# A change to a kernel

A Trainium2 kernel in raw Bass. Each change is traced through the code before it is run; then its result is given, and at the end why.

## The inputs

From the reference program:

~~~python
D_MODEL = 2048
BATCH = 1
SEQ = 256
DEPTH = 1
CHUNK = 64
MIX_WIDTH = D_MODEL
RET_HEADS = 4
RET_DIM = MIX_WIDTH // 2 // RET_HEADS
RET_WIDTH = RET_HEADS * RET_DIM
ATT_Q_HEADS = 16
ATT_KV_HEADS = 2
ATT_GROUP = ATT_Q_HEADS // ATT_KV_HEADS
ATT_DIM = (MIX_WIDTH - RET_WIDTH) // ATT_Q_HEADS
ATT_WIDTH = ATT_Q_HEADS * ATT_DIM
ATT_KV_WIDTH = ATT_KV_HEADS * ATT_DIM
WINDOW = 128
WINDOW_CHUNKS = WINDOW // CHUNK
D_FF = 5632
CONV_WIDTH = 3
RET_ROT_BASE = 10000.0
EPS = 1e-6
IN_WIDTH = 4 * RET_WIDTH + ATT_WIDTH + 2 * ATT_KV_WIDTH
N_MOD = 6
kernel_name = "hybrid_retention_swa_convglu_adaln"
_drawn_inputs = setup_inputs
def setup_inputs(seed: int = 0) -> dict:
    key = jax.random.key(seed)
    ks = jax.random.split(key, 20)
    f32 = jnp.float32
    n = lambda k, shape, s: jax.random.normal(k, shape, f32) * s
    return {
        "x": n(ks[0], (BATCH, SEQ, D_MODEL), 1.0),
        "c": n(ks[1], (BATCH, D_MODEL), 1.0),
        "w_ada": n(ks[2], (DEPTH, D_MODEL, N_MOD * D_MODEL), 0.5 * D_MODEL ** -0.5),
        "b_ada": n(ks[3], (DEPTH, N_MOD * D_MODEL), 0.02),
        "g_mix": 1.0 + n(ks[4], (DEPTH, D_MODEL), 0.05),
        "w_in": n(ks[5], (DEPTH, D_MODEL, IN_WIDTH), D_MODEL ** -0.5),
        "b_in": n(ks[6], (DEPTH, IN_WIDTH), 0.02),
        "sinks": n(ks[7], (DEPTH, ATT_Q_HEADS), 1.0),
        "w_out": n(ks[8], (DEPTH, MIX_WIDTH, D_MODEL), MIX_WIDTH ** -0.5),
        "g_ffn": 1.0 + n(ks[9], (DEPTH, D_MODEL), 0.05),
        "w_up": n(ks[10], (DEPTH, D_MODEL, 2 * D_FF), D_MODEL ** -0.5),
        "w_conv": n(ks[11], (DEPTH, CONV_WIDTH, D_FF), CONV_WIDTH ** -0.5),
        "b_conv": n(ks[12], (DEPTH, D_FF), 0.02),
        "w_down": n(ks[13], (DEPTH, D_FF, D_MODEL), D_FF ** -0.5),
        "w_final_ada": n(ks[14], (D_MODEL, 2 * D_MODEL), 0.5 * D_MODEL ** -0.5),
        "b_final_ada": n(ks[15], (2 * D_MODEL,), 0.02),
        "g_final": 1.0 + n(ks[16], (D_MODEL,), 0.05),
    }
def setup_inputs(seed=0):
    import zlib
    import numpy as np
    out = dict(_drawn_inputs(seed))
    spreads = {}
    factors = {'g_mix': 4.289, 'b_in': 6.597, 'sinks': 8.0, 'g_ffn': 3.695, 'b_conv': 8.0}
    for name, (base, spread) in spreads.items():
        noise = np.random.default_rng([zlib.crc32(name.encode()), seed]).standard_normal(out[name].shape)
        drawn = base * np.exp(spread * noise) if base else spread * noise
        out[name] = __import__('jax').numpy.asarray(drawn.astype(out[name].dtype))
    for name, factor in factors.items():
        out[name] = (out[name] * factor).astype(out[name].dtype)
    return out
~~~

## The kernel

This version passes the check below. Parts that the changes do not touch are left out, as marked.

~~~python
from contextlib import ExitStack
import numpy as np
import concourse.bass as bass
from concourse import mybir
F32 = mybir.dt.float32
F32R = mybir.dt.float32r
ALU = mybir.AluOpType
ACT = mybir.ActivationFunctionType
P = 128
D, S, FF = 2048, 256, 5632
CHUNK = 64
KT = D // P
TT = S // P
RH, RD = 4, 256
AH, AKV, AD = 16, 2, 64
FT = FF // P
EPS = 1e-6
GW = 1024
RING = 4
# ... lines 20 to 28 left out
HEAD_BANK = (5, 6, 7, 4)
UG = FF // (GW // 2)
STEP_DN = STEP_UP + UG * KT
STEPS = STEP_DN + 2 * FT
LOOP = 8
# ... lines 34 to 39 stand in the diff
    with ctx:
        def sb(name, shape, dt=F32):
            return ctx.enter_context(nc.sbuf_tensor(name, shape, dt))
        def sem(name):
            return ctx.enter_context(nc.semaphore(name))
# ... lines 45 to 54 left out
        ident = sb("ident", [P, P])
        ones = sb("ones", [P, P])
        c_act = sb("c_act", [P, KT])
        c_pad = sb("c_pad", [P, KT, 32])
# ... lines 59 to 67 left out
        smx = sb("smx", [P, 6, 16])
        aqT = arena[:, 0:2048].rearrange("p (i s) -> p i s", s=S)
        k2 = arena[:, 2048:2560].rearrange("p (i s) -> p i s", s=S)
        av = arena[:, 2560:2816].rearrange("p (t d) -> p t d", d=P)
        cs = arena[:, 2816:3328].rearrange("p (i s) -> p i s", s=S)
        p0 = arena[:, 3328:4352].rearrange("p (h k) -> p h k", k=P)
        p1 = arena[:, 4352:6400].rearrange("p (h k) -> p h k", k=S)
# ... lines 75 to 83 left out
        avT = arena[:, 11520:11520 + S]
# ... lines 85 to 94 left out
        ps = ctx.enter_context(nc.psum_tensor("ps", [P, 8, 512], F32))
# ... lines 96 to 105 left out
        ada_in = [sem(f"ada_in{i}") for i in range(2 * RING)]
        bias_in = sem("bias_in")
        hi_ready = sem("hi_ready")
        lo_ready = sem("lo_ready")
        step_done = sem("step_done")
# ... lines 111 to 116 stand in the diff
        cact_ready = sem("cact_ready")
        ones_ready = sem("ones_ready")
# ... lines 119 to 128 left out
        aq_ready = sem("aq_ready")
        k2_ready = sem("k2_ready")
        vt_ps = sem("vt_ps")
        av_ready = sem("av_ready")
# ... lines 133 to 135 left out
        sc_ps = sem("sc_ps")
        sc_done = sem("sc_done")
        nm_ready = sem("nm_ready")
        exp_done = sem("exp_done")
        esink = sem("esink")
        p_norm = sem("p_norm")
# ... lines 142 to 144 left out
        att_ready = sem("att_ready")
# ... lines 146 to 175 left out
        dve_link = sem("dve_link")
# ... lines 177 to 180 left out
            return raw[:, raw_slot(step), step % 2 * GW:(step % 2 + 1) * GW]
        def raw_value(step):
# ... lines 183 to 198 stand in the diff
            return job % 4 if job < JOB_GT2 else (job - JOB_GT2) % 4
# ... lines 200 to 205 stand in the diff
        def _(sp):
            def load(chunk, src, k=2):
# ... lines 208 to 214 left out
            sp.dma_start(ident[:, :], eye[:, :]).then_inc(rows_in, 16)
# ... lines 216 to 230 left out
            for step in range(STEP_RQB):
                job, i = divmod(step, FRONT)
                sp.wait_ge(ada_in[i], 16 * (2 * job + 2))
# ... lines 234 to 288 left out
            sp.dma_start(g_fin, g_final.rearrange("(a n) -> a n", a=1).broadcast_to([P, D])).then_inc(gfin_in, 16)
# ... lines 290 to 298 left out
        def _(pool):
# ... lines 300 to 302 left out
            def column(job):
                if job < JOB_SH2:
                    return job * 512
                part = {JOB_SH2: 3 * D, JOB_SC2: 4 * D, JOB_GT1: 2 * D, JOB_GT2: 5 * D, JOB_FSC: D, JOB_FSH: 0}
                return part[job - job % 2] + (job % 2) * GW
            def start_acc(job):
                a, col = acc[:, acc_of(job), :], column(job)
                before = [j for j in range(job) if acc_of(j) == acc_of(job)]
                if before and before[-1] < JOB_GT1:
                    pool.wait_ge(ada_red, before[-1] + 1)
                elif before:
# ... lines 314 to 323 stand in the diff
                    pool.dma_start(a[0:1, :], b_final_ada[col:col + GW].rearrange("(a n) -> a n", a=1)).then_inc(bias_in, 16)
            def load_unit(job, k, slot):
                col, dst = column(job), ada_of_slot(slot).rearrange("p (a n) -> p a n", a=1)
                if job < JOB_SH2:
                    src = ada_2k[:, bass.ds(k, 1), :, col:col + 512]
                    dst = dst.rearrange("p a (s n) -> p a s n", s=2)
                else:
                    src = (ada_k if job < JOB_FSC else fin_k)[:, bass.ds(k, 1), col:col + GW]
                pool.dma_start(dst, src).then_inc(ada_in[slot], 16)
            def eight_units(job, turn):
                for i in range(2 * RING):
                    if i % 2 == 0 and (job or turn):
                        pool.wait_ge(ada_pe, turn * RING + (PAIRS * job - RING + i // 2 + 1))
# ... lines 337 to 347 stand in the diff
            nc.gpsimd.memset(pick[:, :], 0.0).then_inc(ones_ready, 1)
            pool.wait_ge(ones_ready, 2)
            for j in range(4):
                nc.gpsimd.memset(pick[32 * j:32 * (j + 1), j % 2:j % 2 + 1], 1.0).then_inc(ones_ready, 1)
            pool.wait_ge(ones_ready, 6)
# ... lines 353 to 374 stand in the diff
                act.wait_ge(raw_in[raw_slot(step)], raw_value(step))
                if step >= RING:
                    act.wait_ge(step_done, step - RING + 1)
                nc.scalar.activation(whi[:, step % RING, :], raw_of(step), ACT.Copy).then_inc(hi_ready, 1)
            def hi_turn(i, step0, steps):
# ... lines 380 to 382 left out
                nc.scalar.activation(whi[:, i % RING, :], raw_of(step0 + i),
                                     ACT.Copy).then_inc(hi_ready, 1)
# ... lines 385 to 387 left out
            def modulate(k, kind, src, tmp_base, h_base):
                if k >= 2:
                    act.wait_ge(hlo_ready, h_base + k - 1)
                nc.scalar.activation(mod_tmp[:, k % 2, :], src, ACT.Identity, scale=mod_col[:, kind, k:k + 1],
                                     bias=mod_col[:, kind + 1, k:k + 1]).then_inc(tmp_ready, 1)
                act.wait_ge(tmp_ready, tmp_base + k + 1)
                nc.scalar.activation(hhi[:, k, :], mod_tmp[:, k % 2, :], ACT.Copy).then_inc(hhi_ready, 1)
# ... lines 395 to 402 left out
            nc.scalar.activation(c_pad[:, :, 0], c_act[:, :], ACT.Copy).then_inc(cact_ready, 1)
# ... lines 404 to 417 left out
            for job in range(4):
                act.wait_ge(mod_ready, job + 1)
# ... lines 420 to 422 left out
            def queries():
                act.wait_ge(step_done, AQ_STEPS[-1] + 1)
                for i in range(8):
                    nc.scalar.activation(aqT[:, i, :], ps[:, i // 2, (i % 2) * S:(i % 2 + 1) * S], ACT.Identity,
                                         bias=conv_col2[:, 2 * FT + i:2 * FT + i + 1]).then_inc(aq_ready, 1)
# ... lines 428 to 433 left out
            def key_heads():
                act.wait_ge(step_done, STEP_RQB)
                for head in range(AKV):
                    src = slice(AD * head, AD * (head + 1))
                    for half in range(2):
                        nc.scalar.activation(k2[AD * half:AD * (half + 1), head, :], ps[src, 4, 0:S], ACT.Identity,
                                             bias=conv_col2[src, 2 * FT + 8:2 * FT + 9]).then_inc(k2_ready, 1)
                nc.scalar.activation(avT, ps[:, 4, S:2 * S], ACT.Identity,
                                     bias=conv_col2[:, 2 * FT + 9:2 * FT + 10]).then_inc(k2_ready, 1)
            def exps(batch, part):
                act.wait_ge(nm_ready, 2 * batch + 2)
                for i in range(8 * part, 8 * part + 8):
                    pt = (p0, p1)[i % 2][:, i // 2, :]
                    nc.scalar.activation(pt, pt, ACT.Exp, bias=smx[:, 2, i:i + 1], scale=AD ** -0.5,
# ... lines 448 to 456 stand in the diff
                if n >= 2:
                    act.wait_ge(pt_used, n - 1)
                nc.scalar.activation(pT[:, h % 2, :], ps[:, h % 2, 0:320], ACT.Copy).then_inc(pt_done, 1)
# ... lines 460 to 467 left out
            def mix_hi(b):
                act.wait_ge(mixt_ps, b + 1)
                nc.scalar.activation(hhi[:, 2 * b:2 * b + 2, :].rearrange("p k s -> p (k s)"), ps[:, 4 + b, :],
                                     ACT.Copy).then_inc(hhi_ready, 1)
            for p in range(STEP_WO0 - STEP_RQB):
# ... lines 473 to 475 left out
                elif p == 2:
                    key_heads()
                elif p == 3:
                    retention_in(RQA_STEPS[-1] + 1, qT, 0, rq_raw, range(2))
                elif p == 10:
                    retention_in(STEP_RK, qT, 0, rq_raw, range(2, RH))
                elif p in (11, 12):
                    exps(0, p - 11)
                elif p == 26:
# ... lines 485 to 490 stand in the diff
                    probs_out(0, p - 16)
# ... lines 492 to 499 left out
                if 51 <= p < 55:
                    i = p - 51
                    act.wait_ge(att_ready, 2 * i + 2)
# ... lines 503 to 597 left out
        def _(dve):
            links = [0]
            def link(ins):
                links[0] += 1
                ins.then_inc(dve_link, 1)
                dve.wait_ge(dve_link, links[0])
# ... lines 604 to 611 left out
            def ada_row(a, w, c_col):
                nc.vector.scalar_tensor_tensor(a, w, c_col, a, ALU.mult, ALU.add).then_inc(ada_acc, 1)
            def ada(job, k):
# ... lines 615 to 637 stand in the diff
                        ins = nc.vector.tensor_copy(dst, src)
# ... lines 639 to 645 stand in the diff
            def h_lo(k, base):
                dve.wait_ge(hhi_ready, base + k + 1)
                return nc.vector.tensor_tensor(hlo[:, k, :], mod_tmp[:, k % 2, :], hhi[:, k, :],
                                               ALU.subtract).then_inc(hlo_ready, 1)
            def rstd_of(dst, src, n):
                link(nc.vector.tensor_scalar(dst, src, 1.0 / n, EPS, ALU.mult, ALU.add))
                nc.vector.reciprocal(dst, dst).then_inc(var_ready, 1)
            dve.wait_ge(ssq_ready, 2)
            rstd_of(rstd[:, 0:2], ssq[:, 0:2], D)
            dve.wait_ge(rstd_ready, 1)
            for t in range(TT):
                nc.vector.tensor_scalar(xn1[:, t, :], xb[:, t, :], rstd[:, t:t + 1], None, ALU.mult).then_inc(xn_ready, 1)
# ... lines 658 to 663 left out
            for dst, col, count in ((g_col[:, :, :].rearrange("p i k -> p (i k)"), 0, 2 * KT), (conv_col[:, :], 32, 2 * FT),
                                    (conv_col2[:, :], 128, 2 * FT + 10),
                                    (rqk_col[:, :, :].rearrange("p e h -> p (e h)"), 256, 16)):
# ... lines 667 to 673 stand in the diff
                pe_rows(job)
                mod_cols(job, 7, 8 * job)
# ... lines 676 to 679 left out
                    if job == 3 and i > 3:
                        unit(i - 4)
# ... lines 682 to 688 stand in the diff
                if i == 0:
                    dve.wait_ge(raw_done, 2 * RH)
# ... lines 691 to 693 left out
                    ins = nc.vector.tensor_tensor(rot_tmp[:, 0], od, sin, ALU.mult)
                elif i == 1:
                    ins = nc.vector.tensor_tensor(rot_tmp[:, 1], ev, sin, ALU.mult)
                elif i == 2:
                    dve.wait_ge(rot_done, n + 2)
                    ins = nc.vector.tensor_tensor(ev, ev, cos, ALU.mult)
                elif i == 3:
                    ins = nc.vector.tensor_tensor(od, od, cos, ALU.mult)
                elif i == 4:
                    dve.wait_ge(rot_done, n + 3)
                    ins = nc.vector.tensor_tensor(ev, ev, rot_tmp[:, 0], ALU.subtract)
                else:
                    dve.wait_ge(rot_done, n + 4)
                    ins = nc.vector.tensor_tensor(od, od, rot_tmp[:, 1], ALU.add)
# ... lines 708 to 716 stand in the diff
                sk = sink_b[:, 8 * batch:8 * batch + 8].rearrange("p (h a) -> p h a", a=1).broadcast_to([P, 8, 2])
                def pair(r):
                    return smx[:, r, :].rearrange("p (h a) -> p h a", a=2)
# ... lines 720 to 740 stand in the diff
            for p in range(STEP_WO0 - STEP_RQB):
# ... lines 742 to 754 stand in the diff
                    for i in range(3 * (p - 25), min(3 * (p - 24), 16)):
                        scores_out(1, i)
                    if p == 30:
# ... lines 758 to 771 stand in the diff
                    t = p - 42
                    for b in range(2):
                        nc.vector.tensor_tensor(v_sb[:, t, b * 512:(b + 1) * 512], ps[:, 4 + 2 * t + b, :],
                                                gate[:, b * 512:(b + 1) * 512], ALU.add).then_inc(v_ready, 1)
                elif p in (47, 49, 51, 53):
# ... lines 777 to 779 left out
                    nc.vector.tensor_tensor(sT[:, h, :], ps[:, 4 + h, 0:384], dec[:, h, :], ALU.mult).then_inc(st_ready, 1)
                if 52 <= p < 56:
                    att_lo(p - 52)
                for _ in range(units_at(p)):
                    unit(units)
                    units += 1
            for i in range(KT):
                lo(STEP_WO0 + i)
                if i == 2:
                    dve.wait_ge(step_done, STEP_WO0)
                    for n in range(4):
                        t, b = n // 2, n % 2
                        nc.vector.tensor_tensor(g_sb[:, t, b * 512:(b + 1) * 512], ps[:, n, :],
                                                gate[:, GW + b * 512:GW + (b + 1) * 512], ALU.add).then_inc(g_raw, 1)
# ... lines 794 to 796 left out
                elif i in (5, 6):
                    dve.wait_ge(rstd_ready, 2)
                    dve.wait_ge(g_ready, 2)
                    for n in range(4 * (i - 5), 4 * (i - 5) + 4):
                        h, t = n // 2, n % 2
                        g = g_sb[:, t, h * RD:(h + 1) * RD]
                        nc.vector.scalar_tensor_tensor(g, ps[:, 4 + h, t * RD:(t + 1) * RD], rstd[:, n:n + 1], g,
                                                       ALU.mult, ALU.mult).then_inc(mix_ready, 1)
# ... lines 805 to 810 left out
                for _ in range(units_at(STEP_WO0 - STEP_RQB + i)):
                    unit(units)
                    units += 1
            def residual(n, bank0, part, gt_base, res_tmp):
                t, b = (n % 4) // 2, 2 * (n // 4) + n % 2
                dve.wait_ge(gt_ready, gt_base + b + 1)
                link(nc.vector.tensor_tensor(res_tmp, ps[:, bank0 + n % 4, :], gate[:, b * 512:(b + 1) * 512], ALU.mult))
                xs = xb[:, t, b * 512:(b + 1) * 512]
                nc.vector.tensor_tensor(xs, xs, res_tmp, ALU.add).then_inc(part, 1)
                dve.wait_ge(part, n + 1)
            dve.wait_ge(x_again, 16)
            for i in range(KT):
# ... lines 823 to 829 stand in the diff
                lo(step)
            for n in range(4, 8):
                dve.wait_ge(*((out_ps, n - 3) if n < 7 else (step_done, STEP_UP)))
                residual(n, 4, x1_part, 0, res1_tmp)
            def total_rstd(done):
                dve.wait_ge(done, 8)
                s = ssq[:, 8:16].rearrange("p (g t b) -> p t g b", g=2, t=2)
                half = ssq[:, 0:4].rearrange("p (t b) -> p t b", t=2)
                link(nc.vector.tensor_tensor(half, s[:, :, 0, :], s[:, :, 1, :], ALU.add))
                link(nc.vector.tensor_tensor(rstd[:, 0:2].rearrange("p (t b) -> p t b", b=1), half[:, :, 0:1], half[:, :, 1:2],
                                             ALU.add))
                rstd_of(rstd[:, 0:2], rstd[:, 0:2], D)
# ... lines 842 to 845 left out
            for b in range(4):
                cb = slice(b * 512, (b + 1) * 512)
                nc.vector.tensor_scalar(xn[:, 0, cb], xb[:, 0, cb], rstd[:, 0:1], None, ALU.mult).then_inc(xn2_dve, 1)
# ... lines 849 to 933 left out
            for t in range(TT):
                for q in range(2):
# ... lines 936 to 938 left out
                    if q == 0:
                        nc.vector.scalar_tensor_tensor(blocks, blocks, rstd[:, t:t + 1], ps[:, 0:2, :],
                                                       ALU.mult, ALU.add).then_inc(y_ready, 1)
                    else:
                        link(nc.vector.scalar_tensor_tensor(xs, xs, rstd[:, t:t + 1], g_fin[:, GW:D], ALU.mult, ALU.mult))
                        nc.vector.tensor_tensor(blocks, blocks, ps[:, 2:4, :], ALU.add).then_inc(y_ready, 1)
        @block.tensor
        def _(pe):
# ... lines 947 to 950 left out
            def columns(slot, k, start, bank_of, cols=None, order=range(4), free=None):
                for b in order:
                    if free and free[b]:
                        pe.wait_ge(*free[b])
                    for m in (2 * b, 2 * b + 1):
                        c0 = cols(m) if cols else slice(m * P, (m + 1) * P)
                        last = passes(bank_of(b)[:, (m % 2) * S:(m % 2 + 1) * S],
                                      (whi[:, slot, c0], wlo[:, slot, c0]), (hhi[:, k, :], hlo[:, k, :]),
                                      start and m % 2 == 0, True)
                last.then_inc(step_done, 1)
            def tokens(slot, k, start, bank0, order=range(4), free=None, final=False):
                for n in order:
# ... lines 963 to 965 left out
                    ts, cb = slice(t * P, (t + 1) * P), slice(b * 512, (b + 1) * 512)
                    last = passes(ps[:, bank0 + n, :], (hhi[:, k, ts], hlo[:, k, ts]),
                                  (whi[:, slot, cb], wlo[:, slot, cb]), start, True)
                    if final and n < 3:
# ... lines 970 to 980 stand in the diff
            def sum_rows(job, bank0, done):
                pe.wait_ge(ada_acc, rows_before(job + 1))
                for b in range(2):
# ... lines 984 to 998 stand in the diff
            pe.wait_ge(cact_ready, 2)
            for n in range(4):
                ada_pair(0, n)
            pe.wait_ge(rows_in, 16 * 9)
            pe.wait_ge(xn_ready, TT)
            for k in range(KT):
                if k == 14:
                    pe.wait_ge(xt_even, 1)
                for t in range(TT):
                    c0 = (k % 2) * S + t * P
                    last = nc.tensor.transpose(ps[:, x_bank(k // 2), c0:c0 + P], xn1[:, t, k * P:(k + 1) * P], ident[:, :])
                if k % 2:
                    last.then_inc(xt_ps, 1)
            pe.wait_ge(xt_even, 4)
            pe.wait_ge(xt_odd, 4)
            for col, n, src in ((0, 2 * KT, rows[0:2 * KT, 0, 0:P]), (32, 2 * FT, rows[0:2 * FT, 1, 0:P]),
                                (128, 2 * FT + 10, rows[0:2 * FT + 10, 2, 0:P]), (256, 8, rows[0:8, 3, 0:RD:2]),
                                (264, 8, rows[0:8, 3, 1:RD:2])):
                nc.tensor.transpose(ps[:, 4, col:col + n], src, ident[0:n, 0:n]).then_inc(cols_ps, 1)
            def keys_values(n):
                pe.wait_ge(lo_ready, AK_STEPS[n] + 1)
                slot = AK_STEPS[n] % RING
                for i in range(AK_TILES):
                    k, c0 = AK_TILES * n + i, i * AKV_W
                    for part in range(2):
                        c = slice(c0 + part * P, c0 + (part + 1) * P)
                        last = passes(ps[:, 4, part * S:(part + 1) * S], (whi[:, slot, c], wlo[:, slot, c]),
                                      (hhi[:, k, :], hlo[:, k, :]), k == 0 and part == 0, True)
                last.then_inc(step_done, 1)
# ... lines 1028 to 1032 left out
            def two_heads(step, k0, heads, free=None):
                pe.wait_ge(lo_ready, step + 1)
                slot = step % RING
                for h in heads:
                    if free and h == heads[-1]:
                        pe.wait_ge(*free)
                    for kk in range(2):
                        for e in range(2):
                            first = kk * (GW // 2) + (h - heads[0]) * RD
                            c = slice(first + e, first + RD, 2)
                            last = passes(ps[:, HEAD_BANK[h], e * S:(e + 1) * S], (whi[:, slot, c], wlo[:, slot, c]),
                                          (hhi[:, k0 + kk, :], hlo[:, k0 + kk, :]), k0 + kk + e == 0, True)
                last.then_inc(step_done, 1)
# ... lines 1046 to 1050 left out
            for job in range(4):
# ... lines 1052 to 1059 left out
                if job < 3:
                    ada_pair(job + 1, 1)
                two_heads(RQA_STEPS[2 * job], k, (0, 1))
                if job < 3:
                    ada_pair(job + 1, 2)
                att_queries(k + 2)
                if job < 3:
                    ada_pair(job + 1, 3)
                att_queries(k + 3)
                if job < 3:
                    for n in range(4, 8):
                        ada_pair(job + 1, n)
                two_heads(RQA_STEPS[2 * job + 1], k + 2, (0, 1))
# ... lines 1073 to 1089 stand in the diff
                nc.tensor.matmul(o[:, P:2 * P], v1, pr[:, 192:320], start=False, stop=False, skip_group_check=True)
                last = nc.tensor.matmul(o[:, P:P + 64], v0, pr[:, P:192], start=False, stop=True, skip_group_check=True)
                last.then_inc(pt_used, 1)
            def att_head(batch, h):
                n = 8 * batch + h
                if h < 8:
                    pe.wait_ge(p_norm, 16 * batch + 2 * h + 2)
                    if h >= 2:
                        pe.wait_ge(pt_done, n - 1)
                    bank = ps[:, h % 2, :]
                    nc.tensor.transpose(bank[:, 0:P], p0[:, h, :], ident[:, :])
                    nc.tensor.transpose(bank[:, P:192], p1[0:64, h, 0:P], ident[0:64, 0:64])
                    nc.tensor.transpose(bank[:, 192:320], p1[:, h, P:2 * P], ident[:, :]).then_inc(pt_ps, 1)
                if h:
                    att_values(batch, h - 1)
            def ret_scores(h):
                for m, cols in ((0, slice(0, S)), (1, slice(P, S))):
                    o = ps[:, 4 + h, m * S:m * S + cols.stop - cols.start]
                    for e in range(2):
                        last = nc.tensor.matmul(o, kT[:, h, e, m * P:(m + 1) * P], qT[:, h, e, cols],
                                                start=m == 0 and e == 0, stop=e == 1, skip_group_check=True)
                last.then_inc(st_ps, 1)
# ... lines 1112 to 1119 left out
            freed = {STEP_RK: [(rq_raw, 2 * h + 2) for h in range(RH)],
                     STEP_RV: [(rk_raw, 2 * HEAD_BANK.index(4 + n) + 2) for n in range(4)],
                     STEP_RG: [(mod_ready, 6), (pt_done, 16), (att_ready, 7), (att_ready, 8)]}
            pe.wait_ge(mod_ready, 4)
            for p in range(STEP_WO0 - STEP_RQB):
# ... lines 1125 to 1128 left out
                else:
                    pe.wait_ge(lo_ready, step + 1)
                    if step < STEP_RV:
                        columns(step % RING, k, k == 0, lambda b: ps[:, HEAD_BANK[b], :], split_dims, order, freed.get(step))
                    elif step < STEP_RG:
# ... lines 1134 to 1149 stand in the diff
                    if p == 22:
                        pe.wait_ge(att_ready, 4)
# ... lines 1152 to 1163 stand in the diff
                        pe.wait_ge(v_ready, 4)
                    ret_scores((p - 44) // 2)
                elif p in (49, 51, 53, 55):
                    ret_values((p - 49) // 2)
            for i in range(KT):
# ... lines 1169 to 1172 left out
                if i in (5, 6):
                    for b in (2 * (i - 5), 2 * (i - 5) + 1):
                        pe.wait_ge(mix_ready, 2 * b + 2)
                        for j in range(4):
                            k, t = 2 * b + j // 2, j % 2
                            last = nc.tensor.transpose(ps[:, 4 + b, j * P:(j + 1) * P], g_sb[:, t, k * P:(k + 1) * P],
                                                       ident[:, :])
                        last.then_inc(mixt_ps, 1)
# ... lines 1181 to 1190 left out
            def x_tiles(k0):
# ... lines 1192 to 1196 left out
                for k in (k0, k0 + 1):
                    for t in range(TT):
                        c0 = (k % 2) * S + t * P
                        last = nc.tensor.transpose(ps[:, (k // 2) % 4, c0:c0 + P], xn[:, t, k * P:(k + 1) * P], ident[:, :])
# ... lines 1201 to 1274 left out
~~~

## The check

Each version is built for the chip and then run in the instruction-level simulator with its race detector on. The run must end, and the outputs must be finite and agree with the reference within bounds. A version can fail by a data race, a semaphore race, a deadlock, NaN or inf, wrong values, a read of memory that it has not written, or a refusal by the build. The simulator fills memory that was never written with NaN and refuses most reads of bytes that still belong to an earlier tile.

## Change 1, to the kernel above

~~~diff
--- before.py
+++ after.py
@@ -34,6 +34,10 @@
 ADA_PAIRS = 4
 JOB_SH2, JOB_SC2, JOB_GT1, JOB_GT2, JOB_FSC, JOB_FSH = 4, 6, 8, 10, 12, 14
 JOBS = 16
+JOB_DVE = JOB_SH2 + 1
+MIXED = [(JOB_DVE + n // KT, n % KT, False) if i < 4 else (JOB_SH2, 2 * g + i - 4, True)
+         for g in range(KT // 2) for i, n in enumerate([4 * g, 4 * g + 1, 4 * g + 2, 4 * g + 3, 0, 0])]
+PAIR_AT = [4 * n + 1 for n in range(KT // 2)]
 def build(nc, x, c, w_ada, b_ada, g_mix, w_in, b_in, sinks, w_out, g_ffn, w_up, w_conv, b_conv,
           w_down, w_final_ada, b_final_ada, g_final, rot, decay, masks, eye, out):
     ctx = ExitStack()
@@ -111,6 +115,8 @@
         acc_zero = sem("acc_zero")
         ada_acc = sem("ada_acc")
         ada_pe = sem("ada_pe")
+        ada_rows = sem("ada_rows")
+        den_ready = sem("den_ready")
         pad_zero = sem("pad_zero")
         ada_red = sem("ada_red")
         mod_ready = sem("mod_ready")
@@ -183,16 +189,22 @@
             chunks = range(raw_slot(step), step // 2 + 1, RING)
             return sum(32 if STEP_UP <= 2 * chunk < STEP_DN or 2 * chunk < STEP_RQB else 16 for chunk in chunks)
         def rows_before(job):
-            return job if type(job) is int and job < JOB_SH2 else KT * job - 15 * JOB_SH2
+            return KT * job - KT * JOB_DVE
         def bias_value(job):
-            return 32 * (job + 1) if type(job) is int and job < JOB_SH2 else 16 * job + 16 * (JOB_SH2 + 1)
+            return 32 * (job + 1) if type(job) is int and job <= JOB_SH2 else 16 * job + 16 * (JOB_DVE + 1)
         PAIRS = KT // 2
+        def mixed_at(job, k):
+            return [(j, n) for j, n, _ in MIXED].index((job, k))
         def ada_slot(job, k):
-            return k % (2 * RING) if job < JOB_SH2 else k % RING
+            return k % (2 * RING) if job < JOB_SH2 else mixed_at(job, k) % RING if job <= JOB_SC2 else k % RING
         def ada_of_slot(slot):
             return ada_raw[:, slot, :] if slot < RING else ada_more[slot - RING]
         def ada_value(job, k):
-            return 16 * (2 * job + k // 8 + 1) if job < JOB_SH2 else 16 * (4 * job - 8 + k // RING + 1)
+            if job < JOB_SH2:
+                return 16 * (2 * job + k // 8 + 1)
+            if job <= JOB_SC2:
+                return 16 * (2 * JOB_SH2 + mixed_at(job, k) // RING + 1)
+            return 16 * (4 * job - 8 + k // RING + 1)
         def x_bank(b):
             return (0, 1, 2, 3, 4, 5, 6, 0)[b]
         def acc_of(job):
@@ -200,6 +212,8 @@
         def mod_parts(job):
             if job < JOB_SH2:
                 return [(1, 4 * job, 4, slice(0, 8, 2)), (0, 4 * job, 4, slice(1, 8, 2))]
+            if job == JOB_SH2:
+                return [(3, 0, 4, slice(0, 8, 2)), (3, 4, 4, slice(1, 8, 2))]
             return [(3 if job < JOB_SC2 else 2, 8 * (job % 2), 8, slice(0, 8))]
         H_ATT, H_RET, H_UP, H_ACT = KT, KT + 4, KT + 8, 2 * KT + 8
         @block.sync
@@ -314,10 +328,10 @@
                     pool.wait_ge(gt_ps, 2 * (before[-1] - JOB_GT1 + 1))
                 nc.gpsimd.memset(a, 0.0).then_inc(acc_zero, 1)
                 pool.wait_ge(acc_zero, job + 1)
-                if job < JOB_SH2:
+                if job <= JOB_SH2:
                     for j in range(2):
-                        pool.dma_start(a[32 * j:32 * j + 1, 0:512], b_ada[0:1, j * D + col:j * D + col + 512])\
-                            .then_inc(bias_in, 16)
+                        first = col + j * (D if job < JOB_SH2 else 512)
+                        pool.dma_start(a[32 * j:32 * j + 1, 0:512], b_ada[0:1, first:first + 512]).then_inc(bias_in, 16)
                 elif job < JOB_FSC:
                     pool.dma_start(a[0:1, :], b_ada[0:1, col:col + GW]).then_inc(bias_in, 16)
                 else:
@@ -337,11 +351,21 @@
                     load_unit(job, turn * 8 + i, i)
             def four_units(job, turn):
                 for i in range(RING):
-                    if job == JOB_SH2 and type(turn) is int:
-                        pool.wait_ge(ada_pe, PAIRS * JOB_SH2 - RING + i // 2 + 1)
+                    pool.wait_ge(ada_acc, turn * RING + (rows_before(job) - RING + i + 1))
+                    load_unit(job, turn * RING + i, i)
+            def mixed_units():
+                for u, (job, k, _) in enumerate(MIXED):
+                    if u < RING:
+                        pool.wait_ge(ada_pe, PAIRS * JOB_SH2 - RING + u // 2 + 1)
                     else:
-                        pool.wait_ge(ada_acc, turn * RING + (rows_before(job) - RING + i + 1))
-                    load_unit(job, turn * RING + i, i)
+                        slot_free(u - RING)
+                    load_unit(job, k, u % RING)
+            def slot_free(u):
+                job, k, on_pe = MIXED[u]
+                if on_pe:
+                    pool.wait_ge(ada_pe, PAIRS * JOB_SH2 + k // 2 + 1)
+                else:
+                    pool.wait_ge(ada_acc, rows_before(job) + k + 1)
             nc.gpsimd.memset(c_pad[:, :, :], 0.0).then_inc(pad_zero, 1)
             start_acc(0)
             nc.gpsimd.memset(ones[:, :], 1.0).then_inc(ones_ready, 1)
@@ -353,22 +377,32 @@
             def next_acc(job):
                 pool.wait_ge(bias_in, bias_value(job))
                 start_acc(job + 1)
-            early = (0, 1, 2, 4, 5, 6, 8)
-            for job in range(JOBS):
-                if job in (0, JOB_SH2):
-                    (four_units if job else eight_units)(job, 0)
-                if job in early:
+            eight_units(0, 0)
+            next_acc(0)
+            eight_units(0, 1)
+            for job in range(1, JOB_SH2):
+                next_acc(job)
+                with pool.Fori(0, 2) as turn:
+                    eight_units(job, turn)
+                if job == JOB_SH2 - 1:
+                    next_acc(JOB_SH2)
+                    next_acc(JOB_DVE)
+            mixed_units()
+            for job in range(JOB_SC2, JOBS - 1):
+                early = job in (JOB_SC2, JOB_GT1)
+                if early:
                     next_acc(job)
-                if job == 0:
-                    eight_units(0, 1)
-                elif job < JOB_SH2:
-                    with pool.Fori(0, 2) as turn:
-                        eight_units(job, turn)
-                else:
-                    with pool.Fori(1 if job == JOB_SH2 else 0, KT // RING) as turn:
+                if job == JOB_SC2 + 1:
+                    for i in range(RING):
+                        slot_free(len(MIXED) - RING + i)
+                        load_unit(job, i, i)
+                if job > JOB_SC2:
+                    with pool.Fori(1 if job == JOB_SC2 + 1 else 0, KT // RING) as turn:
                         four_units(job, turn)
-                if job not in early and job < JOBS - 1:
+                if not early:
                     next_acc(job)
+            with pool.Fori(0, KT // RING) as turn:
+                four_units(JOBS - 1, turn)
         @block.scalar
         def _(act):
             def hi(step):
@@ -448,9 +482,14 @@
                                          accum_out=smx[:, 3, i:i + 1]).then_inc(exp_done, 1)
                 if part:
                     nc.scalar.activation(smx[:, 4, :], smx[:, 4, :], ACT.Exp).then_inc(esink, 1)
+            def normalise(batch, part):
+                act.wait_ge(den_ready, batch + 1)
+                for i in range(4 * part, 4 * part + 4):
+                    pt = (p0, p1)[i % 2][:, i // 2, :]
+                    nc.scalar.activation(pt, pt, ACT.Copy, scale=smx[:, 5, i:i + 1]).then_inc(p_norm, 1)
             def att_tile(n):
                 act.wait_ge(pt_used, 2 * n + 2)
-                nc.scalar.activation(aqT[:, n, :], ps[:, 2 + n % 2, 0:S], ACT.Copy).then_inc(att_ready, 1)
+                nc.scalar.activation(aqT[:, n, :], ps[:, 2 + (n % 2 if n >= 4 else 0), 0:S], ACT.Copy).then_inc(att_ready, 1)
             def probs_out(batch, h):
                 n = 8 * batch + h
                 act.wait_ge(pt_ps, n + 1)
@@ -485,6 +524,10 @@
                     retention_in(STEP_RV, kT, 1, rk_raw)
                 elif p in (32, 33):
                     exps(1, p - 32)
+                elif 13 <= p < 17:
+                    normalise(0, p - 13)
+                elif 34 <= p < 38:
+                    normalise(1, p - 34)
                 elif p == 41:
                     act.dma_start(dec, decay[:, :, :]).then_inc(dec_in, 16)
                 if 16 <= p < 24:
@@ -615,23 +658,24 @@
                 if k == 0:
                     dve.wait_ge(bias_in, bias_value(job))
                 dve.wait_ge(ada_in[ada_slot(job, k)], ada_value(job, k))
-                dve.wait_ge(ada_acc, rows_before(job) + k)
+                if rows_before(job) + k:
+                    dve.wait_ge(ada_acc, rows_before(job) + k)
                 ada_row(acc[:, acc_of(job), :], ada_of_slot(ada_slot(job, k)), c_act[:, k:k + 1])
             def pe_rows(job):
                 dve.wait_ge(bias_in, bias_value(job))
                 dve.wait_ge(ada_pe, PAIRS * (job + 1))
                 a = acc[:, acc_of(job), 0:512]
-                nc.vector.tensor_tensor(a, ps[:, 7, :], a, ALU.add).then_inc(ada_acc, 1)
+                nc.vector.tensor_tensor(a, ps[:, 7 if job < JOB_SH2 else 3, :], a, ALU.add).then_inc(ada_rows, 1)
             def ada_turn(job, buf, turn, i):
                 if i == 0:
-                    dve.wait_ge(bias_in, job * 16 + 16 * (JOB_SH2 + 1))
-                dve.wait_ge(ada_in[i], job * 64 + turn * 16 + ada_value(JOB_SH2, 0) - 64 * JOB_SH2)
+                    dve.wait_ge(bias_in, bias_value(job))
+                dve.wait_ge(ada_in[i], job * 64 + turn * 16 + ada_value(JOB_GT2, 0) - 64 * JOB_GT2)
                 dve.wait_ge(ada_acc, rows_before(job) + turn * RING + i)
                 ada_row(acc[:, bass.ds(buf, 1), :], ada_raw[:, i:i + 1, :], c_act[:, bass.ds(turn * RING + i, 1)])
             def mod_cols(job, bank, col0):
                 dve.wait_ge(ada_red, job + 1)
                 parts = mod_parts(job)
-                for kind, k, count, cols in parts:
+                for n, (kind, k, count, cols) in enumerate(parts):
                     src = ps[:, bank, col0:col0 + 8][:, cols]
                     dst = mod_col[:, kind, k:k + count]
                     if kind % 2:
@@ -639,7 +683,7 @@
                     else:
                         ins = nc.vector.scalar_tensor_tensor(dst, src, 1.0, g_col[:, kind // 2, k:k + count],
                                                              ALU.add, ALU.mult)
-                    if kind == parts[-1][0]:
+                    if n == len(parts) - 1:
                         ins.then_inc(mod_ready, 1)
                     else:
                         link(ins)
@@ -667,7 +711,7 @@
                 nc.vector.tensor_copy(dst, ps[:, 4, col:col + count]).then_inc(cols_ready, 1)
             dve.wait_ge(cols_ready, 4)
             def unit(n):
-                ada(4 + n // KT, n % KT)
+                ada(JOB_DVE + n // KT, n % KT)
             for step in range(3):
                 lo(step)
             for job in range(4):
@@ -682,7 +726,7 @@
             def values_out():
                 dve.wait_ge(const_in, 16 * 2)
                 dve.wait_ge(vt_ps, 1)
-                nc.vector.tensor_copy(av.rearrange("p t d -> p (t d)"), ps[:, 3, 0:2 * P]).then_inc(av_ready, 1)
+                nc.vector.tensor_copy(av.rearrange("p t d -> p (t d)"), ps[:, 2, 0:2 * P]).then_inc(av_ready, 1)
             def rotate(dst, raw_done, n, i):
                 ev, od = dst[:, :, 0, :], dst[:, :, 1, :]
                 cos, sin = (cs[:, j:j + 1, :].broadcast_to([P, RH, S]) for j in range(2))
@@ -708,9 +752,9 @@
                 ins.then_inc(rot_done, 1)
             def scores_out(batch, i):
                 t, n = i % 2, 16 * batch + i
-                dve.wait_ge(sc_ps, n + 1)
+                dve.wait_ge(sc_ps, n - t + 2)
                 pt, mk = ((p0, mask[:, 0:P]), (p1, mask[:, P:P + S]))[t]
-                nc.vector.tensor_tensor_reduce(pt[:, i // 2, :], ps[:, i % 4, 0:(1 + t) * P], mk, 1.0, -3e38,
+                nc.vector.tensor_tensor_reduce(pt[:, i // 2, :], ps[:, i // 2 % 3, t * S:t * S + (1 + t) * P], mk, 1.0, -3e38,
                                                ALU.add, ALU.max, smx[:, 0, i:i + 1]).then_inc(sc_done, 1)
             def maxima(batch):
                 dve.wait_ge(sc_done, 16 * batch + 16)
@@ -720,21 +764,17 @@
                 link(nc.vector.scalar_tensor_tensor(pair(1), pair(0), AD ** -0.5, sk, ALU.mult, ALU.max))
                 nc.vector.tensor_scalar(smx[:, 2, :], smx[:, 1, :], -1.0, None, ALU.mult).then_inc(nm_ready, 1)
                 nc.vector.tensor_tensor(pair(4), sk, pair(1), ALU.subtract).then_inc(nm_ready, 1)
-            def normalise(batch, part):
-                if part == 0:
-                    dve.wait_ge(exp_done, 16 * batch + 16)
-                    dve.wait_ge(esink, batch + 1)
-                    link(nc.vector.tensor_tensor(smx[:, 5, :], smx[:, 3, :], smx[:, 4, :], ALU.add))
-                    link(nc.vector.reciprocal(smx[:, 5, :], smx[:, 5, :]))
-                for i in range(4 * part, 4 * part + 4):
-                    pt = (p0, p1)[i % 2][:, i // 2, :]
-                    nc.vector.tensor_scalar(pt, pt, smx[:, 5, i:i + 1], None, ALU.mult).then_inc(p_norm, 1)
+            def denominators(batch):
+                dve.wait_ge(exp_done, 16 * batch + 16)
+                dve.wait_ge(esink, batch + 1)
+                link(nc.vector.tensor_tensor(smx[:, 5, :], smx[:, 3, :], smx[:, 4, :], ALU.add))
+                nc.vector.reciprocal(smx[:, 5, :], smx[:, 5, :]).then_inc(den_ready, 1)
             def att_lo(i):
                 dve.wait_ge(hhi_ready, H_ATT + i + 1)
                 nc.vector.tensor_tensor(hlo[:, 8 + 2 * i:10 + 2 * i, :], aqT[:, 2 * i:2 * i + 2, :],
                                         hhi[:, 8 + 2 * i:10 + 2 * i, :], ALU.subtract).then_inc(hlo_ready, 1)
-            none_at = (11, 30, 31, 33, 41, 42, 43, 59, 66, 71)
-            two_at = (2, 13, 16, 18, 21, 34, 35, 36, 37, 38, 39, 40, 44, 45, 46, 50)
+            none_at = (7, 11, 24, 26, 30, 32, 33, 42, 45, 52, 57, 59, 63, 65, 68, 70, 71)
+            two_at = (0, 17, 25, 34, 35, 37)
             units = 3
             def units_at(p):
                 return 0 if p in none_at else 2 if p in two_at else 1
@@ -742,13 +782,15 @@
                 lo(STEP_RQB + p)
                 if p == 4:
                     values_out()
-                if 4 <= p < 10:
-                    for i in range(3 * (p - 4), min(3 * (p - 3), 16)):
+                if p == PAIR_AT[-1] + 3:
+                    pe_rows(JOB_SH2)
+                if 5 <= p < 11:
+                    for i in range(3 * (p - 5), min(3 * (p - 4), 16)):
                         scores_out(0, i)
-                    if p == 9:
+                    if p == 10:
                         maxima(0)
-                elif 13 <= p < 17:
-                    normalise(0, p - 13)
+                elif p == 13:
+                    denominators(0)
                 elif 17 <= p < 23:
                     rotate(qT, rq_raw, 0, p - 17)
                 elif 25 <= p < 31:
@@ -758,14 +800,13 @@
                         maxima(1)
                 elif p in (31, 32, 33):
                     rotate(kT, rk_raw, 6, p - 31)
-                elif 34 <= p < 38:
-                    normalise(1, p - 34)
+                elif p == 34:
+                    denominators(1)
                 elif p in (38, 39, 40):
                     rotate(kT, rk_raw, 6, p - 35)
                 elif p == 41:
-                    dve.wait_ge(ada_red, 6)
-                    mod_cols(4, 0, 0)
-                    mod_cols(5, 0, 8)
+                    mod_cols(JOB_SH2, 0, 0)
+                    mod_cols(JOB_DVE, 0, 8)
                 elif p in (42, 43):
                     dve.wait_ge(rot_done, 12)
                     dve.wait_ge(step_done, STEP_RG)
@@ -823,7 +864,7 @@
                 lo(STEP_WO1 + i)
                 if i in (4, 6, 8, 10):
                     residual((i - 4) // 2, 0, x1_part, 0, res1_tmp)
-                if units < 6 * KT:
+                if units < 5 * KT:
                     unit(units)
                     units += 1
             for step in range(STEP_UP, STEP_UP + 3):
@@ -970,11 +1011,14 @@
                         last.then_inc(out_ps, 1)
                 last.then_inc(step_done, 1)
             def sum_columns(job, bank, col0):
-                pe.wait_ge(ada_acc, rows_before(job + 1))
-                for i in range(4 if job < JOB_SH2 else 0):
+                if job <= JOB_SH2:
+                    pe.wait_ge(ada_rows, job + 1)
+                else:
+                    pe.wait_ge(ada_acc, rows_before(job + 1))
+                for i in range(4 if job <= JOB_SH2 else 0):
                     last = nc.tensor.matmul(ps[:, bank, col0 + 2 * i:col0 + 2 * i + 2],
                                             acc[:, acc_of(job), i * P:(i + 1) * P], pick[:, :], start=True, stop=True)
-                for i in range(0 if job < JOB_SH2 else 8):
+                for i in range(0 if job <= JOB_SH2 else 8):
                     last = nc.tensor.matmul(ps[:, bank, col0 + i:col0 + i + 1], acc[:, acc_of(job), i * P:(i + 1) * P],
                                             ones[:, 0:1], start=True, stop=True)
                 last.then_inc(ada_red, 1)
@@ -984,15 +1028,19 @@
                     nc.tensor.matmul(ps[:, bank0 + b, :], ones[:, :], acc[:, acc_of(job), b * 512:(b + 1) * 512],
                                      start=True, stop=True).then_inc(done, 1)
             def ada_pair(job, n):
-                if job and n == 0:
-                    pe.wait_ge(mod_ready, job)
+                if n == 0:
+                    if job == JOB_SH2:
+                        pe.wait_ge(aq_ready, 8)
+                    elif job:
+                        pe.wait_ge(mod_ready, job)
+                bank = 7 if job < JOB_SH2 else 3
                 for j in range(2):
                     k = 2 * n + j
                     slot = ada_slot(job, k)
                     pe.wait_ge(ada_in[slot], ada_value(job, k))
                     for b in range(2):
                         row = 32 * (2 * j + b)
-                        last = nc.tensor.matmul(ps[row:row + 32, 7, :], c_pad[:, k, :],
+                        last = nc.tensor.matmul(ps[row:row + 32, bank, :], c_pad[:, k, :],
                                                 ada_of_slot(slot)[:, b * 512:(b + 1) * 512],
                                                 start=n == 0, stop=True, skip_group_check=True)
                 last.then_inc(ada_pe, 1)
@@ -1073,17 +1121,17 @@
             keys_values(3)
             def att_scores(batch, i):
                 n, h, t = 16 * batch + i, i // 2, i % 2
-                if i >= 4:
-                    pe.wait_ge(sc_done, n - 3)
+                if i >= 6 and t == 0:
+                    pe.wait_ge(sc_done, n - 4)
                 half = slice(AD * (h % 2), AD * (h % 2 + 1))
-                nc.tensor.matmul(ps[:, i % 4, 0:(1 + t) * P], aqT[half, 4 * batch + h // 2, t * P:(t + 1) * P],
+                nc.tensor.matmul(ps[:, i // 2 % 3, t * S:t * S + (1 + t) * P], aqT[half, 4 * batch + h // 2, t * P:(t + 1) * P],
                                  k2[half, batch, 0:(1 + t) * P], start=True, stop=True).then_inc(sc_ps, 1)
             def att_values(batch, h):
                 n = 8 * batch + h
                 pe.wait_ge(pt_done, n + 1)
-                if h % 2 == 0 and h >= 4:
-                    pe.wait_ge(att_ready, n // 2 - 1)
-                o = ps[AD * (h % 2):AD * (h % 2 + 1), 2 + (h // 2) % 2, :]
+                if h % 2 == 0 and h >= 2 + 2 * batch:
+                    pe.wait_ge(att_ready, n // 2 - batch)
+                o = ps[AD * (h % 2):AD * (h % 2 + 1), 2 + batch * (h // 2 % 2), :]
                 v0, v1 = (av[:, t, AD * batch:AD * (batch + 1)] for t in range(TT))
                 pr = pT[:, h % 2, :]
                 nc.tensor.matmul(o[:, 0:P], v0, pr[:, 0:P], start=True, stop=True, skip_group_check=True)
@@ -1134,16 +1182,19 @@
                         tokens(step % RING, k, k == 0, 4, order, freed.get(step))
                     else:
                         tokens(step % RING, (8 + k) % KT, k == 0, 0, order, freed.get(step))
-                if 1 <= p < 7:
+                if p in PAIR_AT:
+                    ada_pair(JOB_SH2, PAIR_AT.index(p))
+                if 1 <= p < 8:
                     if p == 1:
                         pe.wait_ge(aq_ready, 8)
                         for t in range(TT):
-                            last = nc.tensor.transpose(ps[:, 3, t * P:(t + 1) * P], avT[:, t * P:(t + 1) * P], ident[:, :])
+                            last = nc.tensor.transpose(ps[:, 2, t * P:(t + 1) * P], avT[:, t * P:(t + 1) * P], ident[:, :])
                         last.then_inc(vt_ps, 1)
                     if p == 2:
                         pe.wait_ge(av_ready, 1)
-                    for i in range(3 * (p - 1), min(3 * p, 16)):
-                        att_scores(0, i)
+                    for i in range(3 * (p - 2), min(3 * (p - 1), 16)):
+                        if p > 1:
+                            att_scores(0, i)
                 elif 13 <= p < 22:
                     att_head(0, p - 13)
                 elif 22 <= p < 28:
@@ -1152,12 +1203,14 @@
                     for i in range(3 * (p - 22), min(3 * (p - 21), 16)):
                         att_scores(1, i)
                 elif 34 <= p < 39:
+                    if p == 34:
+                        pe.wait_ge(ada_rows, JOB_SH2 + 1)
                     for h in range(2 * (p - 34), min(2 * (p - 33), 9)):
                         att_head(1, h)
                 elif p == 39:
                     pe.wait_ge(pt_done, 15)
-                    sum_columns(4, 0, 0)
-                    sum_columns(5, 0, 8)
+                    sum_columns(JOB_SH2, 0, 0)
+                    sum_columns(JOB_DVE, 0, 8)
                 elif p in (44, 46, 48, 50):
                     if p == 44:
                         pe.wait_ge(rot_done, 12)
~~~

### Trace

1. Hunks in order.
- Constants: `JOB_DVE`=5; `MIXED`, 48 loads (4 Vector units, then 2 PE units of job 4, eight times); `PAIR_AT`=1,5,…,29.
- Semaphores `ada_rows`, `den_ready`.
- Helpers: `rows_before`, `bias_value`, `ada_slot`, `ada_value`, `mod_parts`.
- Pool: two bias rows for job 4, `mixed_units`, `slot_free`, new job order.
- ACT: `normalise`, taken from Vector; `att_tile` reads bank 2 for batch 0.
- Vector: `pe_rows` on bank 3, `ada_turn`, `mod_cols` increment, unit schedule, `values_out` from bank 2, `scores_out` on banks 0-2, `denominators`, p=41 loses one wait.
- PE: `sum_columns`, `ada_pair` in bank 3, scores banks 0-2, `att_values` bank 2, waits at p=34, sums at p=39.

2. Do load slots and counts agree? u=0: slot 0, value 16*(8+0+1)=144, after two loads in each of jobs 0-3. u=25: slot 1, 16*15. u=47: slot 3, 16*20. Job 7 starts at 16*(28-8+1)=336=16*21. `ada_turn` gives 64*7+528-640=336. These agree.

3. Are slots refilled safely? u=0,1 wait `ada_pe` 29 and u=2,3 wait 30, the job 3 pairs reading k=8..11. Later loads wait `slot_free(u-4)`. Job 7 waits for u=44..47, slots 0..3. Closed.

4. Biases: job 4 ends at 160, job 5 at 176, job 6 at 192. `next_acc` waits for each count before issuing more. `start_acc(6)` needs `ada_red` 3, given in the early job loop. `start_acc(8)` needs `ada_red` 5, `start_acc(9)` needs 6, both from PE p=39. Unit counts done: 3 initially, 5 after p=0, 30 after p=27, 33 after p=33, 42 after p=39, 48 after p=47. Job 8 begins at unit 48, reached at p=48, so no cycle there.

5. Can units and pairs block each other? Pair n needs units 4n and 4n+1: pair 1 at p=5 needs 6 units, done after p=1; pair 4 at p=17 needs 18, done after p=15; pair 7 at p=29 needs 30, done after p=27. The other way, unit 6 at p=2 needs pair 0 (PE p=1), unit 18 at p=16 needs pair 3 (p=13), and unit 30 at p=28 needs pair 6 (p=25). Closed.

6. Job 4 arithmetic: `column(4)`=3D, and halves b=0,1 land in rows 0/64 and 32/96. `pick` puts even row groups in even columns and odd ones in odd columns. `mod_parts` sends even columns to k=0..3 and odd ones to 4..7; bias rows 0 and 32 are 512 apart. `mod_ready` rises once, on n==1. The value is right. `start=n==0` clears each quadrant once, and no other group enters bank 3 before `pe_rows` under the printed bank formulas. Batch 1's bank 3 use follows `pe.wait_ge(ada_rows, JOB_SH2 + 1)`.

7. Scores: head h takes bank h%3, t=0 at columns 0..127, t=1 at 256..511, all within a 512-column bank. `scores_out` waits `n - t + 2`, so both matmuls are complete before Vector reads the bank. Reuse at i=6 waits `sc_done` 2; i=14 waits 10. PE i=8 at p=4 needs `scores_out(0,3)` at Vector p=6; its `sc_ps` 4 came at PE p=3, and unit 9 before it needs no later pair. In batch 1, PE i=8 at p=24 needs Vector p=26; units 27 and 28 at p=25 need at most pair 5, from p=21. Bank 2's value transposes are released by `av_ready` before score 0. Closed.

8. ACT `normalise`: `den_ready` follows `exp_done` 16*(batch+1), which covers the exponentials' writes. Its [P,1] scale row 5 is written by `denominators` before that increment. Batch 1 scores overwrite p0/p1 only after PE's `att_ready` 4, hence after all batch 0 transposes. The scale is a per-partition operand, which the Trainium skill's ScalarE page allows for ACTIVATE.

9. `att_values(0,2)` now waits `att_ready` 1, with bank 2 alone. The call sites of `att_tile` are left out. A call after `probs_out(0,2)` or `probs_out(0,3)` is satisfiable, since head 3's transposes precede that wait. The printed lines do not settle the position. Batch 1 h=4 waits for 12//2-1=5, tile 4: right bank.

10. Is bank 0 safe around p=39 and p=41? PE issues `sum_columns(JOB_SH2, 0, 0)` then `sum_columns(JOB_DVE, 0, 8)`: columns 0..7, then 8..15, of the same bank on all four quadrants. The first increments `ada_red` to 5, the second to 6. The deleted Vector line was `dve.wait_ge(ada_red, 6)`. Now `mod_cols(JOB_SH2, 0, 0)` executes `dve.wait_ge(ada_red, job + 1)`, which is 5, and reads bank 0 at once. Only the later `mod_cols(JOB_DVE, 0, 8)` waits 6.

11. Does something else delay that read until the second sum ends? The second sum waits `ada_acc` 16, met at Vector p=13, so its matmuls follow directly. Vector p=41 begins with `lo(STEP_RQB+41)`; ACT's printed ring rule `act.wait_ge(step_done, step - RING + 1)` reaches only PE step p=37, before p=39. Units 42 and 43 depend on Pool loads of job 7, gated by `ada_acc`, not by `ada_red` 6. `rotate` at 38-40 depends on step outputs through p=23. Nothing printed orders the read after the sum. The Trainium skill's PSUM page says a TensorE write and a VectorE read in one bank and quadrant collide even at disjoint columns, and that the guard goes by bank and quadrant, not by address. The eight writes of job 5 and the two strided reads of job 4 are such a pair.

12. Neighbours: bank 0's later `tokens` write waits `mod_ready` 6, after both readers. Jobs 0-2 in bank 7 are guarded by `pe.wait_ge(mod_ready, job)` before the next pair, and job 3 by `pe.wait_ge(mod_ready, 4)` before the p loop. The p=41 gap stands alone.

13. Ranking: the missing bank guard follows from printed lines. Timing may hide an overlap, but the order is absent. The hidden `att_tile` placement is only a possibility of deadlock. Forecast: an unordered PSUM access on bank 0, PE writing for job 5 while Vector reads job 4's columns.

Verdict before the run: it fails with a data race (chance of passing: 27 in 100).

### Result

The version failed with a data race.

~~~text
PsumBankConflict: PSUM bank conflict (core 0): DVE READ(ps) and the earlier PE WRITE(ps) both use PSUM bank 0, partitions 0-31, and nothing orders them: the earlier instruction is PE instruction #1795 and engine DVE is only synchronized with PE instructions through #1787.
Prior Instruction I-7258 :  PE Matmult out=[dt.float32@ps_set+15:[[4096, 128], [1, 1]]] in=[dt.float32@ones_set:[[128, 128], [1, 1]], dt.float32@acc_set+1920:[[4096, 128], [1, 128]]] start_tensor_calc=True stop_tensor_calc=True tile_size=(128, 128) tile_position=(0, 0)  update:S[ada_red]++1
Current Instruction I-3416 : DVE TensorCopy wait:S[ada_red]>=5 out=[dt.float32@mod_col_set+48:[[64, 128], [1, 4]]] in=[dt.float32@ps_set:[[4096, 128], [2, 4]]]  update:S[dve_link]++1
~~~

## Trying a fix

Steps 10 and 11 found this fault. The eight matmuls after PE #1787, ending at #1795, are `sum_columns(JOB_DVE, 0, 8)`; the DVE read with `S[ada_red]>=5` is `mod_cols(JOB_SH2, 0, 0)`. The deleted wait for 6 must again precede both reads of bank 0.

~~~diff
--- before.py
+++ after.py
@@ -806,4 +806,5 @@
                     rotate(kT, rk_raw, 6, p - 35)
                 elif p == 41:
+                    dve.wait_ge(ada_red, JOB_DVE + 1)
                     mod_cols(JOB_SH2, 0, 0)
                     mod_cols(JOB_DVE, 0, 8)
~~~

`ada_red` reaches 6 only on the last matmul of job 5, and PE matmuls complete in order, so both groups in bank 0 have ended before either Vector read. The later PE write still waits for `mod_ready` 6. The second sum needs `ada_acc` 16, met long before p=41, so the wait adds no cycle. Jobs 6 onward had not all run when the message came, so the new load order could still hide a fault there. Chance of passing: 82 in 100.

The patched version passed the check.

The pass confirms that a wait for `ada_red` 6 before both reads orders bank 0; the patched version was not run on a chip. The patch cures the fault. It gives up only the chance for `mod_cols(JOB_SH2, 0, 0)` to start before the job 5 sums end, and keeps the rest of the change. The forecast's doubt about the load order of the later jobs did not come true in this check.

## Why change 1 failed

The rule is the PSUM page's of the Trainium skill: a TensorE write and a VectorE read of one bank and quadrant collide even at disjoint columns. Before the change, `dve.wait_ge(ada_red, 6)` stood before both reads and covered both sums. By that page an overlap on a chip raises `PSUM_COLLISION` and can corrupt the read; whether the two overlap in time there was not tried.

The trace in hindsight. Step 10 decided the case, and step 11 rightly found no other printed order; its `ada_acc` 16 at Vector p=13 recounts correctly.

Step 9 left the position of the `att_tile` calls open because those lines are left out. The repair leaves them untouched and the patched version passed, so in the simulator that doubt about deadlock is settled. The same pass agrees with the slot, pair and score-bank counts of steps 2 to 7. Step 13 named no second certain fault, and none showed.

To carry over. When a wait in front of several PSUM reads is removed because each reader waits for its own producer, check whether another engine can still access any columns of the same bank and quadrant. Each such pair of accesses needs an order one way or the other: the read waits for the last such writer's count, as here, or the writer waits until the read has ended.
